# Attention weight turning moved from a DRAM round trip to on-chip copies, with the split-weight buffers re-divided to make room

A Trainium2 kernel in Tile, reviewed for correctness before it was run.

## The reference

~~~python
import math
import jax, jax.numpy as jnp
from jax import lax
import numpy as np
D_MODEL = 2048
BATCH = 1
SEQ = 512
DEPTH = 1
N_MIXERS = 4
PLE_DIM = 256
EPS = 1e-6
BLOCK = 128
SWA_HEADS = 32
SWA_KV_HEADS = 4
SWA_HEAD_DIM = 64
SWA_GROUP = SWA_HEADS // SWA_KV_HEADS
SWA_WIDTH = SWA_HEADS * SWA_HEAD_DIM
SWA_KV_WIDTH = SWA_KV_HEADS * SWA_HEAD_DIM
WINDOW = 128
REL_BUCKETS = 32
REL_MAX_DIST = 128
CONV_WIDTH = D_MODEL
CONV_TAPS = 3
SSM_WIDTH = D_MODEL
SSM_GROUP = 16
SSM_STATE = 64
SSM_GROUPS = SSM_WIDTH // SSM_GROUP
DT_MIN = 1e-3
DT_MAX = 1e-1
FOX_HEADS = 32
FOX_HEAD_DIM = 64
FOX_WIDTH = FOX_HEADS * FOX_HEAD_DIM
kernel_name = 'hybrid_swa_conv_s5_fox_trunk'
def n_layers_of(m):
    return len(range(m, DEPTH, N_MIXERS))
def rmsnorm(x, g):
    x32 = x.astype(jnp.float32)
    y = x32 * lax.rsqrt(jnp.mean(x32 * x32, axis=-1, keepdims=True) + EPS)
    return (y * g.astype(jnp.float32)).astype(x.dtype)
def t5_bucket(dist):
    max_exact = REL_BUCKETS // 2
    d = np.maximum(dist, 1).astype(np.float32)
    large = max_exact + (np.log(d / max_exact) / np.log(REL_MAX_DIST / max_exact) * (REL_BUCKETS - max_exact)).astype(np.int32)
    large = np.minimum(large, REL_BUCKETS - 1)
    return np.where(dist < max_exact, dist, large).astype(np.int32)
def swa_mixer(h, w_in, w_out, sinks, rel_bias):
    bsz, seq, _ = h.shape
    nb = seq // BLOCK
    q, k, v, gate = jnp.split(h @ w_in, [SWA_WIDTH, SWA_WIDTH + SWA_KV_WIDTH, SWA_WIDTH + 2 * SWA_KV_WIDTH], axis=-1)
    q = q.reshape(bsz, nb, BLOCK, SWA_KV_HEADS, SWA_GROUP, SWA_HEAD_DIM)
    k = k.reshape(bsz, nb, BLOCK, SWA_KV_HEADS, SWA_HEAD_DIM)
    v = v.reshape(bsz, nb, BLOCK, SWA_KV_HEADS, SWA_HEAD_DIM)
    prev = lambda t: jnp.concatenate([jnp.zeros_like(t[:, :1]), t[:, :-1]], axis=1)
    kb = jnp.concatenate([prev(k), k], axis=2)
    vb = jnp.concatenate([prev(v), v], axis=2)
    qi = np.arange(BLOCK)[:, None]
    kj = np.arange(2 * BLOCK)[None, :]
    dist = qi + BLOCK - kj
    band = (dist >= 0) & (dist < WINDOW)
    exists = (np.arange(nb)[:, None, None] * BLOCK - BLOCK + kj[None]) >= 0
    mask = jnp.asarray(band[None] & exists)[None, :, None, None]
    bucket = t5_bucket(np.clip(dist, 0, None))
    bias = rel_bias.astype(jnp.float32)[bucket]
    bias = bias.transpose(2, 0, 1).reshape(SWA_KV_HEADS, SWA_GROUP, BLOCK, 2 * BLOCK)
    scores = jnp.einsum('bnqhgd,bnjhd->bnhgqj', q, kb).astype(jnp.float32) * (SWA_HEAD_DIM ** -0.5) + bias
    scores = jnp.where(mask, scores, jnp.finfo(jnp.float32).min)
    sink = sinks.astype(jnp.float32).reshape(SWA_KV_HEADS, SWA_GROUP)[:, :, None, None]
    m = jnp.maximum(scores.max(axis=-1, keepdims=True), sink)
    e = jnp.exp(scores - m)
    probs = e / (e.sum(axis=-1, keepdims=True) + jnp.exp(sink - m))
    out = jnp.einsum('bnhgqj,bnjhd->bnqhgd', probs.astype(vb.dtype), vb).reshape(bsz, seq, SWA_WIDTH)
    return (out * jax.nn.silu(gate)) @ w_out
def conv_mixer(h, w_in, conv_kernel, w_out):
    seq = h.shape[1]
    bg, cg, u, gate = jnp.split(h @ w_in, 4, axis=-1)
    z = cg * u
    zp = jnp.pad(z, ((0, 0), (CONV_TAPS - 1, 0), (0, 0)))
    conv = zp[:, 0:seq] * conv_kernel[0]
    for tap in range(1, CONV_TAPS):
        conv = conv + zp[:, tap:tap + seq] * conv_kernel[tap]
    y = bg * conv
    return (y * jax.nn.silu(gate)) @ w_out
def _complex_linear_combine(left, right):
    a1r, a1i, b1r, b1i = left
    a2r, a2i, b2r, b2i = right
    return (a1r * a2r - a1i * a2i, a1r * a2i + a1i * a2r,
            a2r * b1r - a2i * b1i + b2r, a2r * b1i + a2i * b1r + b2i)
def ssm_mixer(h, w_in, lam_re, lam_im, log_dt, b_re, b_im, c_re, c_im, d_skip, w_glu, b_glu, w_out):
    f32 = jnp.float32
    bsz, seq, _ = h.shape
    u, gate = jnp.split(h @ w_in, 2, axis=-1)
    u32 = u.astype(f32)
    ug = u32.reshape(bsz, seq, SSM_GROUPS, SSM_GROUP)
    dt = jnp.exp(log_dt.astype(f32))[:, None]
    lr = lam_re.astype(f32)
    li = lam_im.astype(f32)
    mag = jnp.exp(lr * dt)
    ab_re = mag * jnp.cos(li * dt)
    ab_im = mag * jnp.sin(li * dt)
    den = lr * lr + li * li
    nr = ab_re - 1.0
    coef_re = ((nr * lr + ab_im * li) / den)[..., None]
    coef_im = ((ab_im * lr - nr * li) / den)[..., None]
    br = b_re.astype(f32)
    bi = b_im.astype(f32)
    bb_re = coef_re * br - coef_im * bi
    bb_im = coef_re * bi + coef_im * br
    bu_re = jnp.einsum('bsgc,gnc->bsgn', ug, bb_re)
    bu_im = jnp.einsum('bsgc,gnc->bsgn', ug, bb_im)
    a_re = jnp.broadcast_to(ab_re[None, None], (1, seq, SSM_GROUPS, SSM_STATE))
    a_im = jnp.broadcast_to(ab_im[None, None], (1, seq, SSM_GROUPS, SSM_STATE))
    _, _, s_re, s_im = lax.associative_scan(_complex_linear_combine, (a_re, a_im, bu_re, bu_im), axis=1)
    y = jnp.einsum('bsgn,gcn->bsgc', s_re, c_re.astype(f32)) - jnp.einsum('bsgn,gcn->bsgc', s_im, c_im.astype(f32))
    y = y.reshape(bsz, seq, SSM_WIDTH) + d_skip.astype(f32) * u32
    y = jax.nn.gelu(y)
    ga, gb = jnp.split(y @ w_glu.astype(f32) + b_glu.astype(f32), 2, axis=-1)
    y = (ga * jax.nn.sigmoid(gb)).astype(h.dtype)
    return (y * jax.nn.silu(gate)) @ w_out
def fox_mixer(h, w_in, w_fg, b_fg, w_out):
    f32 = jnp.float32
    bsz, seq, _ = h.shape
    nb = seq // BLOCK
    q, k, v, gate = jnp.split(h @ w_in, 4, axis=-1)
    q = q.reshape(bsz, nb, BLOCK, FOX_HEADS, FOX_HEAD_DIM).transpose(1, 0, 2, 3, 4)
    k = k.reshape(bsz, seq, FOX_HEADS, FOX_HEAD_DIM)
    v = v.reshape(bsz, seq, FOX_HEADS, FOX_HEAD_DIM)
    log_f = jax.nn.log_sigmoid((h @ w_fg).astype(f32) + b_fg.astype(f32))
    csum = jnp.cumsum(log_f, axis=1)
    c_keys = csum.transpose(0, 2, 1)[:, :, None, :]
    c_q = csum.reshape(bsz, nb, BLOCK, FOX_HEADS).transpose(1, 0, 3, 2)
    kpos = jnp.arange(seq)
    neg = jnp.finfo(f32).min
    def block(args):
        n, qn, cn = args
        s = jnp.einsum('bqhd,bkhd->bhqk', qn, k).astype(f32) * (FOX_HEAD_DIM ** -0.5)
        s = s + cn[..., None] - c_keys
        qpos = n * BLOCK + jnp.arange(BLOCK)
        s = jnp.where(kpos[None, :] <= qpos[:, None], s, neg)
        pr = jax.nn.softmax(s, axis=-1)
        return jnp.einsum('bhqk,bkhd->bqhd', pr.astype(v.dtype), v)
    out = lax.map(block, (jnp.arange(nb), q, c_q))
    out = out.transpose(1, 0, 2, 3, 4).reshape(bsz, seq, FOX_WIDTH)
    return (out * jax.nn.silu(gate)) @ w_out
def setup_inputs(seed: int = 0) -> dict:
    key = jax.random.key(seed)
    ks = iter(jax.random.split(key, 40))
    f32 = jnp.float32
    nrm = lambda shape, scale: jax.random.normal(next(ks), shape, f32) * scale
    na, nc, ns, nf = (n_layers_of(m) for m in range(N_MIXERS))
    return {
        'x': nrm((BATCH, SEQ, D_MODEL), 1.0),
        'p': nrm((DEPTH, BATCH, SEQ, PLE_DIM), 1.0),
        'norm_g': 1.0 + nrm((DEPTH, D_MODEL), 0.01),
        'final_g': 1.0 + nrm((D_MODEL,), 0.01),
        'rel_bias': nrm((REL_BUCKETS, SWA_HEADS), 0.5),
        'swa_w_in': nrm((na, D_MODEL, 2 * SWA_WIDTH + 2 * SWA_KV_WIDTH), D_MODEL ** -0.5),
        'swa_w_out': nrm((na, SWA_WIDTH, D_MODEL), SWA_WIDTH ** -0.5),
        'swa_sinks': nrm((na, SWA_HEADS), 1.0),
        'conv_w_in': nrm((nc, D_MODEL, 4 * CONV_WIDTH), D_MODEL ** -0.5),
        'conv_kernel': nrm((nc, CONV_TAPS, CONV_WIDTH), CONV_TAPS ** -0.5),
        'conv_w_out': nrm((nc, CONV_WIDTH, D_MODEL), CONV_WIDTH ** -0.5),
        'ssm_w_in': nrm((ns, D_MODEL, 2 * SSM_WIDTH), D_MODEL ** -0.5),
        'ssm_lam_re': -0.5 + nrm((ns, SSM_GROUPS, SSM_STATE), 0.01),
        'ssm_lam_im': jnp.broadcast_to(math.pi * jnp.arange(SSM_STATE, dtype=f32), (ns, SSM_GROUPS, SSM_STATE)) + nrm((ns, SSM_GROUPS, SSM_STATE), 0.01),
        'ssm_log_dt': jax.random.uniform(next(ks), (ns, SSM_GROUPS), f32, math.log(DT_MIN), math.log(DT_MAX)),
        'ssm_b_re': nrm((ns, SSM_GROUPS, SSM_STATE, SSM_GROUP), (2 * SSM_GROUP) ** -0.5),
        'ssm_b_im': nrm((ns, SSM_GROUPS, SSM_STATE, SSM_GROUP), (2 * SSM_GROUP) ** -0.5),
        'ssm_c_re': nrm((ns, SSM_GROUPS, SSM_GROUP, SSM_STATE), SSM_STATE ** -0.5),
        'ssm_c_im': nrm((ns, SSM_GROUPS, SSM_GROUP, SSM_STATE), SSM_STATE ** -0.5),
        'ssm_d': nrm((ns, SSM_WIDTH), 1.0),
        'ssm_w_glu': nrm((ns, SSM_WIDTH, 2 * SSM_WIDTH), SSM_WIDTH ** -0.5),
        'ssm_b_glu': nrm((ns, 2 * SSM_WIDTH), 0.01),
        'ssm_w_out': nrm((ns, SSM_WIDTH, D_MODEL), SSM_WIDTH ** -0.5),
        'fox_w_in': nrm((nf, D_MODEL, 4 * FOX_WIDTH), D_MODEL ** -0.5),
        'fox_w_fg': nrm((nf, D_MODEL, FOX_HEADS), D_MODEL ** -0.5),
        'fox_b_fg': jax.random.uniform(next(ks), (nf, FOX_HEADS), f32, 1.0, 5.0),
        'fox_w_out': nrm((nf, FOX_WIDTH, D_MODEL), FOX_WIDTH ** -0.5),
        'ple_proj': nrm((DEPTH, PLE_DIM, D_MODEL), PLE_DIM ** -0.5),
        'ple_norm': 1.0 + nrm((DEPTH, D_MODEL), 0.01),
        'ple_gate': nrm((DEPTH, D_MODEL, D_MODEL), D_MODEL ** -0.5),
    }
def reference(x, p, norm_g, final_g, rel_bias, swa_w_in, swa_w_out, swa_sinks, conv_w_in, conv_kernel, conv_w_out, ssm_w_in, ssm_lam_re, ssm_lam_im, ssm_log_dt, ssm_b_re, ssm_b_im, ssm_c_re, ssm_c_im, ssm_d, ssm_w_glu, ssm_b_glu, ssm_w_out, fox_w_in, fox_w_fg, fox_b_fg, fox_w_out, ple_proj, ple_norm, ple_gate):
    for i in range(DEPTH):
        mixer, j = i % N_MIXERS, i // N_MIXERS
        hn = rmsnorm(x, norm_g[i])
        if mixer == 0:
            y = swa_mixer(hn, swa_w_in[j], swa_w_out[j], swa_sinks[j], rel_bias)
        elif mixer == 1:
            y = conv_mixer(hn, conv_w_in[j], conv_kernel[j], conv_w_out[j])
        elif mixer == 2:
            y = ssm_mixer(hn, ssm_w_in[j], ssm_lam_re[j], ssm_lam_im[j], ssm_log_dt[j], ssm_b_re[j], ssm_b_im[j], ssm_c_re[j], ssm_c_im[j], ssm_d[j], ssm_w_glu[j], ssm_b_glu[j], ssm_w_out[j])
        else:
            y = fox_mixer(hn, fox_w_in[j], fox_w_fg[j], fox_b_fg[j], fox_w_out[j])
        x = x + y
        emb = p[i] @ ple_proj[i]
        g = jax.nn.sigmoid(rmsnorm(x, ple_norm[i]) @ ple_gate[i])
        x = x + emb * g
    return rmsnorm(x, final_g)
_drawn_inputs = setup_inputs
def setup_inputs(seed=0):
    import zlib
    import numpy as np
    out = dict(_drawn_inputs(seed))
    spreads = {}
    factors = {'norm_g': 8.0,
     'final_g': 34.58,
     'swa_sinks': 50.597,
     'ple_norm': 64.0,
     'p': 3.715,
     'ple_proj': 3.718,
     'ple_gate': 5.561}
    for name, (base, spread) in spreads.items():
        noise = np.random.default_rng([zlib.crc32(name.encode()), seed]).standard_normal(out[name].shape)
        drawn = base * np.exp(spread * noise) if base else spread * noise
        out[name] = __import__('jax').numpy.asarray(drawn.astype(out[name].dtype))
    for name, factor in factors.items():
        out[name] = (out[name] * factor).astype(out[name].dtype)
    return out
~~~

## The kernel before

This version passed the check below.

Parts that the change does not touch are left out, as marked.

~~~python
from contextlib import ExitStack
from functools import partial as partial_of
import numpy as np
import concourse.bass as bass
import concourse.tile as tile
from concourse import mybir
from concourse._compat import with_exitstack
F32 = mybir.dt.float32
F32R = mybir.dt.float32r
AF = mybir.ActivationFunctionType
ALU = mybir.AluOpType
AX = mybir.AxisListType
PSUM = bass.MemoryType.PSUM
D = 2048
S = 512
P = 128
KC = D // P
NB = S // P
HEADS = 32
KVH = 4
HD = 64
PAIRS = HEADS // 2
TWOS = PAIRS // 2
HB = P // 2
UNITS = S // HB
QB = P // 4
KEYS = P + QB
BUCKETS = 32
MAX_DIST = 128
WINDOW = 128
PLE = 256
EPS = 1e-6
MASKED = -3.0e38
TOEP = 384
WARM = 24
XW = S + 1 + 768
# ... lines 37 to 45 left out
def trunk_kernel(ctx: ExitStack, tc: tile.TileContext, a: dict):
    nc = tc.nc
    def pool(name, bufs=1, **kw):
        return ctx.enter_context(tc.tile_pool(name=name, bufs=bufs, **kw))
# ... lines 50 to 53 left out
    others = {"s": banks_s.enter_context(tc.tile_pool(name="psum_s", bufs=2, space=PSUM))}
    pn = const.tile([P, KC], F32, name="pn")
    whole = pool("whole", bufs=4)
    wpool = pool("wpool", bufs=3)
    acts = pool("acts", bufs=KC // 2)
    mid = ExitStack()
    more = mid.enter_context(tc.tile_pool(name="more", bufs=KC // 2))
    def quarter(name):
        return whole.tile([P, 4, S], F32, tag="quarter", name=name)
    def bank(name, tag):
        return others.get(tag, psum).tile([P, 512], F32, tag=tag, name=name)
    WE = 1024
    class Weights:
        def __init__(self, ahead):
            self.srcs, self.ahead, self.raw, self.made = [], ahead, [], []
            self.todo, self.asked, self.apart = [], 0, False
        def add(self, src):
            self.srcs.append(src)
        def load(self, upto):
            for i in range(len(self.raw), upto):
                self.raw.append(wpool.tile([P, WE], F32, tag="wraw", name=f"wraw{i}"))
                nc.sync.dma_start(self.raw[i], self.srcs[i])
        def _make(self, i):
            self.load(min(i + 2, len(self.srcs)))
            raw = self.raw[i]
            hi = wpool.tile([P, WE], F32R, tag="whi", name=f"whi{i}")
            lo = wpool.tile([P, WE], F32R, tag="wlo", name=f"wlo{i}")
            nc.scalar.copy(hi, raw)
            nc.vector.tensor_sub(lo, raw, hi.bitcast(F32))
            self.made.append(tuple(t.rearrange("p (k c) -> p k c", k=8) for t in (hi, lo)))
        def get(self, i):
            while self.asked <= min(i + self.ahead, len(self.srcs) - 1):
                self.todo.append(partial_of(self._make, self.asked))
                self.asked += 1
            while self.todo and not (self.apart and i < len(self.made)):
                self.todo.pop(0)()
            return self.made[i]
    W = Weights(ahead=2)
    def mm3(ps, sh, sl, mh, ml, first, last, more=False):
        nc.tensor.matmul(ps, sh, mh, start=first, stop=False, skip_group_check=more)
        nc.tensor.matmul(ps, sh, ml, start=False, stop=False, skip_group_check=more)
        nc.tensor.matmul(ps, sl, mh, start=False, stop=last, skip_group_check=more)
    sinkb = const.tile([P, TWOS], F32, name="sinkb")
    warm = const.tile([P, 1], F32, tag="one", name="warm")
    nc.vector.memset(warm, 1.0)
    nc.scalar.activation(warm, warm, AF.Sqrt)
    ones = nc.const_aps.tensor(1.0, [P, P], mybir.dt.bfloat16)
    warm_ps = bank("warm_ps", "o")
    for _ in range(WARM):
        nc.tensor.matmul(warm_ps[:, :P], ones, ones, start=True, stop=True)
    xh, xl = [], []
    q_ps = {t: bank(f"qps{t}", "p") for t in range(2)}
    blank = quarter("blank")[:, 0, : P // 2]
    nc.vector.memset(blank, 0.0)
    zeros = blank.bitcast(mybir.dt.bfloat16)
    row_of_ones = nc.const_aps.tensor(1.0, [P, S], mybir.dt.bfloat16)
    for t in range(2):
        nc.tensor.matmul(q_ps[t], zeros, row_of_ones, start=True, stop=False, skip_group_check=True)
    kt_ps = [bank(f"ktps{t}", "s") for t in range(2)]
    v_ps = [bank(f"vps{t}", "ttoo"[t]) for t in range(NB)]
    rstd1 = const.tile([P, NB], F32, name="rstd1")
    ssq1 = const.tile([P, NB], F32, tag="sums", name="ssq1")
# ... lines 116 to 118 left out
    def rsqrt_mean(out, ssq, n, nm):
        w = out.shape[-1]
        of = nm if w == 1 else "r"
        ms, rt, y, t = (
            const.tile([P, 1 if w == 1 else NB], F32, tag=f"{v}_{of}", name=f"{v}_{nm}")[:, :w]
# ... lines 124 to 141 left out
    for kind, c in kinds:
        for n in range(2):
            W.add(a["w_gate_in" if kind == "g" else "w_q"][c][:, n * WE : (n + 1) * WE])
    kvq = mid.enter_context(tc.tile_pool(name="kvq", bufs=1))
    rb = kvq.tile([P, S], F32, name="rb")
    pre = ExitStack()
    start_pool = pre.enter_context(tc.tile_pool(name="start", bufs=3))
    front = ExitStack()
    for k in range(KC):
# ... lines 151 to 156 left out
        both = start_pool.tile([P, 2 * 768], F32R, tag="w0s", name=f"w0s{k}")
# ... lines 158 to 163 left out
        xw = start_pool.tile([P, XW], F32, tag="xw", name=f"xw{k}")
        parts = {0: (0, 2 * half + 1, XW), 1: (0, 3 * half + 1, XW)}.get(k, (0, XW))
        for c0, c1 in zip(parts, parts[1:]):
            nc.sync.dma_start(xw[:, c0:c1], a["first"][k][:, c0:c1])
        xr = xw[:, : 2 * (2 * half + 1)].rearrange("p (n c) -> p n c", n=2)[:, :, :half]
        g1 = xw[:, half : half + 1]
        w_at = {512: half + 1, 0: 3 * half + 1, 256: 4 * half + 1}
        room = acts if k < KC // 2 else more
        h = room.tile([P, S], F32R, tag="ah", name=f"xh{k}")
        l = room.tile([P, S], F32R, tag="al", name=f"xl{k}")
# ... lines 174 to 180 left out
        def weights(c, n, cast):
            src = xw[:, w_at[c] : w_at[c] + n]
            to, rest = part_of(high_at, c, n), part_of(low_at, c) if n == 256 else two_of(low_at)[:, ::-1]
            cast(to, src)
            if n > 256:
                src, to = src.rearrange("p (n c) -> p n c", n=2), two_of(high_at)
            nc.vector.tensor_sub(rest, src, to.bitcast(F32))
        if k == 0:
            first, second = slice(0, 1), slice(1, 2)
# ... lines 190 to 224 left out
        for t in range(2):
            mm3(kt_ps[t], kh[t], kl[t], h, l, f, e)
        for part in "hl" if f else "lh":
            for t in range(NB):
                c = slice(t * P, (t + 1) * P)
                if part == "h":
                    nc.tensor.matmul(v_ps[t], h[:, c], part_of(high_at, 256, 512), start=f, stop=e, skip_group_check=True)
                else:
# ... lines 233 to 235 left out
        if 3 <= k < 3 + NB:
            t = k - 3
            xn = quarter(f"xn{t}").rearrange("p k t -> p (k t)")
            nc.sync.dma_start(xn, a["x"][t * P : (t + 1) * P, :])
            nc.scalar.activation(xn, xn, AF.Square, accum_out=ssq1[:, t : t + 1])
        if k == 9:
# ... lines 242 to 251 left out
    Q = {}
    def evac_q(c, ps, to=None):
        to = ps if to is None else to
        d, u = divmod(c, 2)
        if u == 0:
            Q[d] = kvq.tile([P, S // QB, 4, QB], F32R, tag="q", name=f"q{d}", bufs=2)
# ... lines 258 to 279 left out
    both_kt = kvq.tile([P, 2, S], F32, name="kt")
    kt = [both_kt[:, t] for t in range(2)]
    K = {}
    def make_key(h):
        t, e = divmod(h, 2)
        k = K[h] = kvq.tile([P, S // QB, 2, QB], F32R, tag="k", name=f"k{h}", bufs=2)
        same = slice(64 * e, 64 * e + 64)
        def part(low):
            src = kt[t][same].rearrange("p (j k) -> p j k", k=QB)
            for o in (slice(0, 64), slice(64, 128)):
                if low:
                    nc.vector.tensor_sub(k[o, :, 1], src, k[same, :, 0].bitcast(F32))
                else:
                    nc.scalar.copy(k[o, :, 0], src)
        return partial_of(part, False), partial_of(part, True)
    heads = lambda v: v.rearrange("p (h d) -> p h d", h=KVH)
    V = [kvq.tile([P, KVH, 2, HD], F32R, name=f"V{t}") for t in range(NB)]
    def split(dst, v):
        return (
            lambda: nc.scalar.copy(dst[:, :, 0, :], heads(v)),
            lambda: nc.vector.tensor_sub(dst[:, :, 1, :], heads(v), dst[:, :, 0, :].bitcast(F32)),
        )
    nc.vector.tensor_mul(kt[0], kt_ps[0], rb)
    for part in make_key(0):
        part()
    nc.vector.tensor_mul(kt[1], kt_ps[1], rb)
    full = quarter("values").rearrange("p k (t c) -> p (k t) c", t=2)
    values = [full[:, t] for t in range(NB)]
    for t in range(NB):
# ... lines 309 to 311 left out
        )
    for part in split(V[0], values[0]):
        part()
    relb, tvec = misc[:HEADS, 1, :BUCKETS], misc[:HEADS, 2, :TOEP]
    nc.gpsimd.dma_start(relb, a["rel"])
    nc.gpsimd.memset(tvec, MASKED)
    exact = BUCKETS // 2
    bk = bucket_of(np.arange(WINDOW))
    nc.gpsimd.tensor_copy(tvec[:, P - 1 : P - 1 + exact], relb[:, :exact])
    for b in range(exact, BUCKETS):
        d = np.nonzero(bk == b)[0]
        if len(d):
            lo, n = P - 1 + int(d.min()), len(d)
            nc.gpsimd.tensor_copy(tvec[:, lo : lo + n], relb[:, b : b + 1].to_broadcast([HEADS, n]))
    tdram = tc.dram_tile([HEADS, TOEP], F32, name="tdram")
    nc.gpsimd.dma_start(tdram, tvec)
    pre.close()
    banks_s.close()
    spsum = mid.enter_context(tc.tile_pool(name="psum_w", bufs=1, space=PSUM))
    operands = mid.enter_context(tc.tile_pool(name="operands", bufs=1, reuse_waits="tile"))
    apool = mid.enter_context(tc.tile_pool(name="attn", bufs=1, reuse_waits="tile"))
    U, T, PT, O, gates, biases = {}, {}, {}, {}, {}, {}
    DV = operands.tile([P, NB - 1, 2, KVH * 2 * HD], F32R, name="DV")
    twice = operands.tile([P, KVH * 2 * HD], F32R, name="twice")
    def spread_first():
        src = V[0][:HB].rearrange("p h l d -> p (h l d)").bitcast(F32)
        for o in range(2):
            nc.sync.dma_start(twice[HB * o : HB * o + HB].bitcast(F32), src)
    diffs = {}
    def make_diff(n):
# ... lines 342 to 345 left out
        lower, upper = slice(0, HB), slice(HB, P)
        nc.gpsimd.tensor_sub(v[lower], values[n][lower], values[n - 1][lower])
        nc.gpsimd.tensor_sub(v[upper], values[n - 1][upper], values[n][upper])
        dst = diffs["all"][:, (n - 1) * S : n * S].bitcast(F32R)
        diffs[n] = split(dst.rearrange("p (h l d) -> p h l d", h=KVH, l=2), v)
    def spread_diff(n):
        src = diffs["all"][:, (n - 1) * S : n * S]
        for b in range(2):
            for o in range(2):
                nc.sync.dma_start(DV[HB * o : HB * o + HB, n - 1, b].bitcast(F32), src[HB * b : HB * b + HB])
    def first_chores(i, step):
        if step == 0 and i < NB - 1:
            make_diff(i + 1)
        if step == 0 and i == 1:
            spread_first()
        if step and 1 <= i < NB:
            diffs[i][step - 1]()
        if step == 2 and 1 <= i - 1 < NB:
            spread_diff(i - 1)
        if step and 1 <= i - 2 < NB:
            split(V[i - 2], values[i - 2])[step - 1]()
    def load_bias(d):
        biases[d] = apool.tile([P, KEYS], F32, tag="bias", name=f"bias{d}", bufs=2)
        for h in range(4):
            src = bass.AP(
                tensor=tdram.tensor, offset=tdram.offset + (4 * d + h) * TOEP + P - QB, ap=[[1, QB], [1, KEYS]]
            )
            nc.sync.dma_start(biases[d][QB * h : QB * h + QB], src)
    def scores(i):
        d, g = divmod(i, UNITS)
        if g == 4 and d + 1 < TWOS:
            load_bias(d + 1)
        of_keys = K[d // 2].rearrange("p j l k -> p (j l k)")
        s_ps = spsum.tile([P, 2, S], F32, tag="w", name=f"s{i}")
        number = [min(2 * g + u + 1, 5) * QB for u in range(2)]
        for u in range(2):
            first, n = max(2 * g + u - 4, 0), number[u]
            st = Q[d][:, 2 * g + u].rearrange("p h q -> p (h q)")
            nc.tensor.matmul(s_ps[:, u, : 2 * n], st, of_keys[:, first * 2 * QB : (first * QB + n) * 2], start=True, stop=True)
        W = KEYS + 2
        t = apool.tile([P, 2, W], F32, tag="t", name=f"t{i}", bufs=3)
# ... lines 387 to 389 left out
        def by_block(out, u, n):
            of = s_ps[:, u, : 2 * n].rearrange("p (j l k) -> p l j k", l=2, k=QB)
            return out.rearrange("p (j k) -> p j k", k=QB), of[:, 0], of[:, 1]
        late = QB if g >= 2 else 0
        seen = [t[:, 0, 0 : P + 1], t[:, 1, 1 + late : P + 2 + late] if late else t[:, 1, 0 : P + 1]]
        near = P if g else HB
# ... lines 396 to 398 left out
        pr = [t[:, u, 1 + late * u : 1 + late * u + near] for u in range(2)]
        nc.gpsimd.tensor_copy(two(0, W + W - 1 if late else W, 1), sinkb[:, d : d + 1].unsqueeze(1).to_broadcast([P, 2, 1]))
        for u, n in enumerate(number):
            if n < near:
                nc.gpsimd.memset(t[:, u, 1 + n : 1 + near], MASKED)
        yield
        bias = biases[d][:, ::-1]
        if g < 2:
            for u, n in enumerate(number):
                blocks_of, high, low = by_block(t[:, u, 1 : 1 + n], u, n)
                nc.vector.tensor_add(blocks_of, high, bias[:, KEYS - n :].rearrange("p (j k) -> p j k", k=QB))
            for u, n in enumerate(number):
                blocks_of, high, low = by_block(t[:, u, 1 : 1 + n], u, n)
                nc.vector.tensor_add(blocks_of, low, blocks_of)
        else:
            x = t[:, :, 1 : 1 + KEYS].rearrange("p u (j k) -> p u j k", k=QB)
            of = s_ps[:, :, : 2 * KEYS].rearrange("p u (j l k) -> p u l j k", l=2, k=QB)
            spread = bias.rearrange("p (j k) -> p j k", k=QB).unsqueeze(1).to_broadcast([P, 2, KEYS // QB, QB])
            nc.vector.tensor_add(x, of[:, :, 0], spread)
            nc.vector.tensor_add(x, of[:, :, 1], x)
            nc.vector.tensor_max(two(1, W + P, QB), t[:, :, 1 : 1 + QB], t[:, :, 1 + P : 1 + KEYS])
        sm = apool.tile([P, 24], F32, tag="sm", name=f"sm{i}", bufs=4)
        nc.vector.tensor_reduce(sm[:, 0:2], both, axis=AX.X, op=ALU.max, negate=True)
        yield
        for u in range(2):
            su = seen[u]
            nc.scalar.activation(su, su, AF.Exp, bias=sm[:, u : u + 1], accum_out=sm[:, 2 + u : 3 + u])
        yield
        nc.vector.reciprocal(sm[:, 4:6], sm[:, 2:4])
        yield
        for u in range(2):
            nc.scalar.mul(pr[u], pr[u], sm[:, 4 + u : 5 + u])
        yield
        a, v = divmod(i, 2)
        if not v:
            T[a] = operands.tile([P, 512], F32, tag="turned", name=f"turned{a}", bufs=2)
        to = T[a].rearrange("p (j v u q) -> p v u j q", j=4, v=2, u=2)[:, v]
        for u in range(2):
            out, src = to[:, u], pr[u].rearrange("p (j q) -> p j q", q=QB)
            if g == 0:
                out = to[:, 1, 2 * u : 2 * u + 2]
            if late and (g + u) % 2:
                out, src = (w.rearrange("p (x y) q -> p x y q", x=2) for w in (out, src))
                out = out[:, ::-1]
            nc.vector.transpose(out, src)
    apart_of, back = {}, {}
    def within(v, a):
        return v[:, :, QB if a % (UNITS // 2) == 0 else 0 :]
    def send(a):
        apart_of[a] = tc.dram_tile([P, 512], F32, name=f"turned_of{a}")
        nc.scalar.dma_start(*(within(v.rearrange("p (j x) -> p j x", j=4), a) for v in (apart_of[a], T.pop(a))))
    def fetch(a):
        back[a] = operands.tile([P, 512], F32, tag="back", name=f"back{a}", bufs=2)
        src = apart_of.pop(a).rearrange("(h k) (j x) -> j k h x", h=4, j=4)
        for j in range(4):
            to = back[a][QB * j : QB * j + QB].rearrange("p (h x) -> p h x", h=4)
            nc.sync.dma_start(within(to, a), within(src[j], a))
    def turn(i):
        g = i % UNITS
        a, v = divmod(i, 2)
        src = back[a].rearrange("p (h v x) -> p v h x", h=4, v=2)[:, v]
        r = operands.tile([P, 2, 256], F32R, tag="r", name=f"r{i}", bufs=2)
        if g == 0:
            rh, rl = (r[:, l].rearrange("p (h u q) -> p u h q", h=4, u=2) for l in range(2))
            src = src[:, :, QB:]
            lower, upper = slice(0, HB), slice(HB, P)
            nc.scalar.copy(rh[lower, 0], src[lower])
            nc.scalar.copy(rl[upper, 1], src[upper])
            nc.vector.tensor_sub(rh[upper, 0], src[lower], rh[lower, 0].bitcast(F32))
            nc.vector.tensor_sub(rh[upper, 1], src[upper], rl[upper, 1].bitcast(F32))
            nc.scalar.copy(rh[lower, 1], rl[upper, 1].bitcast(F32))
        else:
            rh, rl = (r[:, l].rearrange("p (h x) -> p h x", h=4) for l in range(2))
            nc.scalar.copy(rh, src)
            nc.vector.tensor_sub(rl, src, rh.bitcast(F32))
        yield
        own = None
        if g >= 2:
            own = operands.tile([P, 2, 256], F32R, tag="own", name=f"own{i}", bufs=2)
            rows = slice(0, P) if g % 2 else slice(0, HB)
            flat = lambda v: v[rows].rearrange("p l (u q) -> p (l u) q", q=HB)
            sign = -1 if g % 2 else 1
            nc.gpsimd.affine_select(
                out=flat(own), in_=flat(r).bitcast(F32), pattern=[[0, 8], [sign, HB]], compare_op=ALU.is_ge, fill=0.0,
                base=-HB - 1 if g % 2 else 0, channel_multiplier=-sign,
# ... lines 484 to 491 left out
    def weigh(i):
        d, g = divmod(i, UNITS)
        n, b = divmod(g, 2)
        kv = d // 2
        r, own = PT.pop(i)
        if g == 0:
            U[d] = both_kt if d == 6 else apool.tile([P, 2, S], F32, tag="u", name=f"u{d}", bufs=2)
# ... lines 499 to 505 left out
        for low in range(2 if g else 0):
            nc.tensor.matmul(out, first, r[:, low], start=low == 0, stop=own is None and low == 1)
        if own is not None:
            nc.tensor.matmul(
# ... lines 510 to 512 left out
        if b:
            dst = U[d][:, :, n * P : (n + 1) * P].rearrange("p u (b q) -> p b u q", b=2)
            lower, upper = slice(0, 64), slice(64, 128)
            tmp = apool.tile([P, 2, 2, HB], F32, tag="tmp", name=f"tmp_{i}", bufs=1)
            for e, (o, x) in enumerate(((lower, upper), (upper, lower))):
                nc.scalar.copy(tmp[o], ops[x, :, :, e, :])
            for e, o in enumerate((lower, upper)):
                nc.vector.tensor_add(dst[o], ops[o, :, :, e, :], tmp[o])
        if g == UNITS - 1:
            for c in (2 * d, 2 * d + 1):
                weighed.add(c)
# ... lines 524 to 532 left out
    def open_gate(c, ps):
# ... lines 534 to 539 left out
        return (
            lambda: nc.vector.tensor_mul(x, ps, rb),
            lambda: nc.scalar.activation(ps, x, AF.Tanh, scale=0.5),
            opened,
        )
# ... lines 545 to 547 left out
    ORDER_OUT, ORDER_PLE = (1, 7, 6, 5, 3, 2, 4), (1, 7, 2, 6, 5, 3, 4)
# ... lines 549 to 552 left out
    SUMS = [("w_out", 7), ("w_out", 5), ("w_out", 6), ("w_out", 4), ("ple_gate", 7), ("ple_gate", 5)]
    BASE = {7: (1, 2), 5: (1, 1), 6: 7, 4: 6}
    MORE = {7: (2, 2), 5: (1, 2), 6: (1, 1), 4: (2, 1)}
    for nm, p in SUMS:
        for jj in range(2):
            for m in range(4):
                t = summed[nm, p, jj, m] = tc.dram_tile([P, WE], F32, name=f"{nm}_{p}_{jj}_{m}")
                copies.append((t, block(nm, *BASE[p], jj, m) if p in (7, 5) else summed[nm, BASE[p], jj, m]))
                adds.append((t, block(nm, *MORE[p], jj, m)))
    for m in range(4):
        summed["ple_gate", 6, 1, m] = tc.dram_tile([P, WE], F32, name=f"ple_gate_6_1_{m}")
    SUM_STEPS = 2 * len(copies) + 6
    SUMS_EARLY = 16
    def sum_weights(i):
        if i % 2 == 0 and i // 2 < len(copies):
            nc.sync.dma_start(*copies[i // 2])
        elif i % 2 == 1 and 0 <= i // 2 - 3 < len(adds):
            nc.gpsimd.dma_start(*adds[i // 2 - 3], accum_op=ALU.add, max_dma_last_dim=8192)
    class Pieces:
        def __init__(self):
# ... lines 573 to 575 left out
        def _prepare(self, i):
            kind, src, key = self.specs[i]
            if kind in ("grow", "again"):
                t = self.grown[key]
                if kind == "grow":
                    nc.gpsimd.dma_start(t, src, accum_op=ALU.add)
                else:
                    nc.gpsimd.dma_start(t, src)
            else:
                if kind == "seed":
                    t = self.grown[key] = rooms[0].tile([P, WE], F32, tag="grown", name=f"grown{i}", bufs=8)
                else:
                    self.raws += 1
                    if far_from <= i < far_to:
                        t = rooms[0].tile([P, WE], F32, tag="grown", name=f"braw{i}", bufs=8)
                    elif rooms and i >= far_to and self.raws % 4 == 0:
                        t = rooms[0].tile([P, WE], F32, tag="fourth", name=f"braw{i}")
                    else:
                        t = wpool.tile([P, WE], F32, tag="wraw", name=f"braw{i}")
                nc.sync.dma_start(t, src)
            self.base[i] = t
        def _split(self, i):
            raw = self.base.pop(i)
            hi = wpool.tile([P, WE], F32R, tag="whi", name=f"bhi{i}")
            lo = wpool.tile([P, WE], F32R, tag="wlo", name=f"blo{i}")
            n = raw.shape[-1]
            nc.scalar.copy(hi[:, :n], raw)
            nc.vector.tensor_sub(lo[:, :n], raw, hi[:, :n].bitcast(F32))
            self.made[i] = tuple([t[:, :512], t[:, 512:]] for t in (hi, lo))
        def split_last(self, k, hi, lo):
            i = len(self.specs) - 8 + k
            raw = self.base.pop(i)
            nc.scalar.copy(hi, raw)
            nc.vector.tensor_sub(lo, raw, hi.bitcast(F32))
            self.made[i] = tuple([t[:, :512], t[:, 512:]] for t in (hi, lo))
        done = raws = 0
        def ahead(self, i):
            last = len(self.specs) - 9
            for n in range(max(i, 0), min(i + 6, last) + 1):
                kind = self.specs[n][0]
                if n not in self.base and n >= self.done and kind not in ("grow", "again", "emb") and (kind == "seed" or n <= i + (5 if far_from <= n < far_to else 4 if i >= far_to else 3)):
                    self._prepare(n)
            first = at_ple[ORDER_PLE[0], 0][0] - 4
            if first <= i < first + 4 and seeds[i - first] not in self.base:
                self._prepare(seeds[i - first])
            while self.done <= min(i + 2, last):
                self._split(self.done)
                self.done += 1
        def get(self, i):
            self.ahead(i)
            key = self.specs[i][2]
            if key is not None:
                n = next((n for n in range(i + 1, len(self.specs)) if self.specs[n][2] == key), None)
                if n is not None:
                    self.due.append((i + (2 if self.specs[i][0] == "seed" else 3), n))
                    self.due.sort()
            while self.due and self.due[0][0] <= i:
                self._prepare(self.due.pop(0)[1])
            return self.made.pop(i)
    B = Pieces()
    def add_stage(nm, order):
        at = {}
        for p in order:
            for jj in range(2):
                at[p, jj] = []
                for m in range(4):
# ... lines 642 to 647 left out
                    kind = "one" if p not in growing else "seed" if p == growing[0] else "grow"
                    if kind == "grow" and (nm, p, jj, m) in summed:
                        kind = "again"
                    B.add(kind, src, (nm, jj, m) if p in growing else None)
                    if nm == "w_out" and (p, jj, m) in EMBED_AT:
                        at.setdefault("embed", []).append(len(B.specs))
                        B.add("emb", None)
        return at
    EMBEDS = {
        (6, 1): [(1, 1)], (5, 0): [(5, 0)], (5, 1): [(5, 1)], (3, 0): [(3, 0)], (3, 1): [(3, 1)],
    }
    EMBED_AT = [
# ... lines 660 to 665 left out
    class Forms:
        def __init__(self, quarters, nm):
            self.q, self.nm, self.made = quarters, nm, {}
        def steps(self, p):
            self.made[p] = []
            for h in range(2):
# ... lines 672 to 681 left out
                for n in range(2):
                    v = src[:, 2 * n : 2 * n + 2]
                    fh = acts.tile([P, 2, 256], F32R, tag="ah", name=f"fh{self.nm}{p}_{h}{n}")
                    fl = acts.tile([P, 2, 256], F32R, tag="al", name=f"fl{self.nm}{p}_{h}{n}")
# ... lines 686 to 697 left out
    def projections():
        parts = {}
        for m, (kind, c) in enumerate(kinds):
            while any(v in chores for v in parts.get(m - 2, ())):
                chores.pop(0)()
            ps = bank(f"{kind}ps{c}", "p")
            for k in range(KC):
                if m == len(kinds) - 1 and k % 8 == 0:
                    B.ahead(k // 8 - 2)
                if m == len(kinds) - 1 and 2 <= k:
                    next(first_form, None)
                wh, wl = W.get(2 * m + k // 8)
                mm3(ps, wh[:, k % 8, :], wl[:, k % 8, :], xh[k], xl[k], k == 0, k == KC - 1)
                if k == KC - 1:
                    if kind == "g" and c % 4 == 0:
                        gates[c // 4] = quarter(f"gate{c // 4}")
                    parts[m] = (evac_q if kind == "q" else open_gate)(c, ps)
                    chores.extend(parts[m])
                yield
    proj = projections()
    load_bias(0)
    W.apart = True
    for n in range(KC):
        next(proj)
        if n % 4 == 3 and W.todo:
            W.todo.pop(0)()
    blocks = TWOS * UNITS
    def sums_in(i):
        if i == 0:
            return range(0, SUMS_EARLY, 2)
        if i < 4:
            return range(4 * i + 3, min(4 * i + 7, SUMS_EARLY), 2)
        n, of = SUM_STEPS - SUMS_EARLY, blocks
        return range(SUMS_EARLY + (i - 4) * n // of, SUMS_EARLY + (i - 3) * n // of)
    left = KC * (len(kinds) - 1)
    def some(of, n=1):
        for _ in range(min(n, len(of))):
            of.pop(0)()
    softmax = iter(())
    total = left
    turned = iter(())
    for i in range(blocks + 9):
        before, softmax = softmax, scores(i) if i < blocks else iter(())
        value = weigh(i - 9) if 9 <= i else iter(())
        next(value, None)
        next(softmax, None)
        next(turned, None)
        next(before, None)
        next(softmax, None)
        first_chores(i, 0)
        if i in (6, 20, 36):
            idle.extend(make_key(1 + i // 16))
        share = total * (i + 1) // (blocks + 8) - total * i // (blocks + 8) if i < blocks + 8 else 0
        left -= share
        for n in range(max(share, 6)):
            if n < share:
                next(proj)
            if n == 4 and i % 2 == 0 and 2 <= i <= blocks + 0:
                send((i - 2) // 2)
            if n == 2 and i % 2 == 0 and 4 <= i <= blocks + 2:
                fetch((i - 4) // 2)
            if n == 2:
                next(turned, None)
            if n == 1:
                next(before, None)
            if n == 2:
                next(value, None)
            if n == 0:
                some(W.todo)
            if n in (0, 4):
                first_chores(i, 1 + n // 4)
                some(chores or idle)
            if n == 2 and len(chores) > 1:
                some(chores)
            if n == 3:
                next(softmax, None)
            if n == 5:
                next(softmax, None)
            if n == 2:
                turned = turn(i - 7) if 7 <= i < blocks + 7 else iter(())
                next(turned, None)
        if i < blocks + 4:
            for n in sums_in(i):
                sum_weights(n)
# ... lines 782 to 790 left out
    x1s = late.tile([P, 4, NB, 512], F32, name="x1s")
    x1 = [x1s[:, j] for j in range(4)]
    ssq2 = const.tile([P, NB, 4], F32, name="ssq2")
    ssq3 = const.tile([P, NB, 5], F32, name="ssq3")
    chain = {}
    def banks(p, jj, nm):
        if p in (6, 5, 3):
            return chain[jj]
        tag = "sp"[jj] if p not in (7, 2) else "to"[jj]
        ps = [bank(f"{nm}{p}_{jj}_{tb}", tag) for tb in range(2)]
        if p == 1:
            chain[jj] = ps
        return ps
    later = []
    def some_later(parts):
        for _ in range(-(-len(later) // parts)):
            later.pop(0)()
    def unit(p, jj, at, forms, todo, between=lambda m, ps: None):
        ps = banks(p, jj, forms.nm)
        f = forms.made[p]
        first = p not in (6, 5, 3)
        for m in range(4):
            bh, bl = B.get(at[p, jj][m])
            for kk in range(2):
                k = 2 * m + kk
                fh, fl = f[m]
                for tb in range(2):
                    mm3(ps[tb], fh[:, kk, blk(tb)], fl[:, kk, blk(tb)], bh[kk], bl[kk], first and k == 0, k == 7, not first)
            some_later(4 - m)
            todo()
# ... lines 821 to 824 left out
    def partial(nm):
        return late.tile([P, 2, 2, 512], F32, tag="partial", name=nm, bufs=3)
# ... lines 827 to 830 left out
    ROOT_AT = (6, 0, 2), (6, 1, 0)
# ... lines 832 to 834 left out
    SQ = P // 4
    apart, gathered = {}, {}
    def turn_blocks(j, th):
# ... lines 838 to 840 left out
        else:
            t = late.tile([P, WE], F32, tag="e", name=f"blocks{j}_{th}", bufs=2)
        to = t.rearrange("p (a k t q) -> p t k a q", a=4, k=4, t=2)
        for tb in range(2):
            assert not missing[j, 2 * th + tb]
            src = x1[j][:, 2 * th + tb, :].rearrange("p (k a q) -> p k a q", k=4, a=4)
            nc.vector.transpose(to[:, tb], src)
        apart[j, th] = tc.dram_tile([P, WE], F32, name=f"apart{j}_{th}")
        nc.gpsimd.dma_start(apart[j, th], t)
    def gather_blocks(j, th):
        src = apart[j, th].rearrange("(b i) (a x) -> a i b x", b=4, a=4)
        room = s1[:, j % 2] if not th else s7[:, 0 if j == 1 else j % 2] if j != 0 else s2[:, 0]
        to = gathered[j, th] = room.rearrange("p n c -> p (n c)")
        for quad in range(4):
            nc.gpsimd.dma_start(to[SQ * quad : SQ * quad + SQ].rearrange("p (b x) -> p b x", b=4), src[quad])
    def scale_turned(j, th):
        if j not in hT:
            hT[j] = swapped[(j + 2) % 4] = quarter(f"hT{j}")
        src = gathered[j, th].rearrange("p (b k t q) -> p k b t q", b=4, k=4, t=2)
        for n in range(4):
            to = hT[j][:, n, th * 256 : th * 256 + 256].rearrange("p (t b q) -> p b t q", t=2, b=4)
            nc.scalar.mul(to, src[:, n], pn[:, 4 * j + n : 4 * j + n + 1])
    turns_at = {
        (2, 0, 0): [(turn_blocks, 2, 0)], (2, 0, 1): [(turn_blocks, 3, 0)],
# ... lines 865 to 874 left out
    def turns_due(at):
        for part, j, th in turns_at.get(at, ()):
            part(j, th)
    ple_forms = Forms(swapped, "g")
    ple_first = ple_forms.steps(1)
    missing = {(j, t): {(0, 0): 2, (1, 0): 3, (0, 1): 1, (1, 1): 2}[t // 2, j // 2] for j in range(4) for t in range(NB)}
    def add_to_x(j, t, sign, ps):
# ... lines 882 to 887 left out
        if not missing[j, t]:
            if j >= 2 and t >= 2:
                squares(t, j)
            else:
                squares_due.append(partial_of(squares, t, j))
    embeds = {
        (c, jj): tc.dram_tile([P, 2, 512], F32, name=f"embeds{c}_{jj}") for c in (1, 5, 3, 4) for jj in range(2)
    }
    class Embedding:
        def __init__(self, at):
            self.at, self.done = at, 0
            flat = lambda v: v.rearrange("p a b c -> p (a b c)")
            v1, v7 = flat(s1), flat(s7)
            self.b1, self.b4, self.b5 = v7[:, :512], v7[:, 512:WE], v7[:, WE:]
            self.b2, self.b3 = v1[:, :WE], v1[:, WE:]
            self.p = s2[:, 0]
            self.forms, self.X, self.temp = {}, {}, {}
# ... lines 905 to 907 left out
        def left(self):
            self.left_of = late.tile([P, 2, 512], F32, tag="spare", name="left_of")
# ... lines 910 to 946 left out
        def make_forms(self):
            r = self.p
            high, low = (late.tile([P, WE], F32R, tag="e", name=f"p_{v}", bufs=2) for v in ("high", "low"))
            rest = late.tile([P, D], F32R, tag="fg", name="p_rest")
# ... lines 951 to 982 left out
        def room(self, c):
            return late.tile([P, 2, 512], F32, tag="grown", name=f"made{c}_{self.done}", bufs=8)
        def keep(self, c, jj, fill, to=None):
            to = self.room(c) if to is None else to
            for tb in range(2):
# ... lines 988 to 1049 left out
    for n, p in enumerate(ORDER_OUT):
# ... lines 1051 to 1057 left out
        for jj in range(2):
            later.extend(held.pop(waiting.get((p, jj)), ()))
            calls = iter(range(4))
            def between(m, ps):
# ... lines 1062 to 1097 left out
    power = const.tile([P, NB], F32, name="power")
    nc.gpsimd.memset(power, -0.5)
    def power_of_mean(out, ssq, nm):
        w = out.shape[-1]
        ms = const.tile([P, NB], F32, tag="ms_r", name=f"ms_{nm}")[:, :w]
# ... lines 1103 to 1105 left out
    rstd2 = const.tile([P, NB], F32, name="rstd2")
    ss2 = const.tile([P, NB], F32, tag="sums", name="ss2")
    done = {t: 0 for t in range(NB)}
    embed_of = {}
    def load_embeds(c, jj):
        t = embed_of[c, jj] = late.tile([P, 2, 512], F32, tag="e", name=f"e{c}_{jj}", bufs=2)
# ... lines 1112 to 1192 left out
    def split_last(k):
# ... lines 1194 to 1196 left out
        lo = late.tile([P, WE], F32R, name=f"low{k}", **tag)
        B.split_last(k, rooms4[k // 2][:, k % 2 * WE : (k % 2 + 1) * WE], lo)
    for n, p in enumerate(ORDER_PLE[:-1]):
# ... lines 1200 to 1207 left out
        for jj in range(2):
            calls = iter(range(4))
            def todo():
# ... lines 1211 to 1222 left out
                if (p, jj, step) == (3, 1, 0):
                    fg = late.tile([P, D], F32, tag="fg", name="fg")
# ... lines 1225 to 1292 left out
    yn2 = const.tile([P, 3], F32, name="yn2")
    ssum = const.tile([P, 3], F32, name="ssum")
# ... lines 1295 to 1343 left out
    base, yn = (const.tile([P, 1], F32, name=f"{v}_3") for v in ("base", "yn"))
# ... lines 1345 to 1407 left out
def kernel(**inputs):
# ... lines 1409 to 1412 left out
    for name, v in laid_out(inputs).items():
        arrays[f"in_{name}"] = v
        aps[name] = nc.dram_tensor(f"in_{name}", v.shape, mybir.dt.from_np(v.dtype), kind="ExternalInput").ap()
    aps["out"] = nc.dram_tensor("out_0", (S, D), F32, kind="ExternalOutput").ap()
# ... lines 1417 to 1421 left out
~~~

## The change

The transposed softmax weights used to go to a DRAM tile and come back rearranged, two units at a time. The new version collects four units in one 1024-wide tile. It moves the twelve off-diagonal 32-partition blocks with SBUF-to-SBUF DMAs and copies the four diagonal blocks on GpSimd. The tile lives in the third buffer of the high and low weight halves, so the projections run with two buffers and look one piece ahead. The output stages get the third buffer back for every third piece.

~~~diff
--- before.py
+++ after.py
@@ -75,10 +75,9 @@
                 nc.sync.dma_start(self.raw[i], self.srcs[i])
         def _make(self, i):
             self.load(min(i + 2, len(self.srcs)))
             raw = self.raw[i]
-            hi = wpool.tile([P, WE], F32R, tag="whi", name=f"whi{i}")
-            lo = wpool.tile([P, WE], F32R, tag="wlo", name=f"wlo{i}")
+            hi, lo = (wpool.tile([P, WE], F32R, tag=f"w{v}", name=f"w{v}{i}", bufs=2) for v in ("hi", "lo"))
             nc.scalar.copy(hi, raw)
             nc.vector.tensor_sub(lo, raw, hi.bitcast(F32))
             self.made.append(tuple(t.rearrange("p (k c) -> p k c", k=8) for t in (hi, lo)))
         def get(self, i):
@@ -87,9 +86,9 @@
                 self.asked += 1
             while self.todo and not (self.apart and i < len(self.made)):
                 self.todo.pop(0)()
             return self.made[i]
-    W = Weights(ahead=2)
+    W = Weights(ahead=1)
     def mm3(ps, sh, sl, mh, ml, first, last, more=False):
         nc.tensor.matmul(ps, sh, mh, start=first, stop=False, skip_group_check=more)
         nc.tensor.matmul(ps, sh, ml, start=False, stop=False, skip_group_check=more)
         nc.tensor.matmul(ps, sl, mh, start=False, stop=last, skip_group_check=more)
@@ -428,36 +427,37 @@
         yield
         for u in range(2):
             nc.scalar.mul(pr[u], pr[u], sm[:, 4 + u : 5 + u])
         yield
-        a, v = divmod(i, 2)
+        a, v = divmod(i, 4)
         if not v:
-            T[a] = operands.tile([P, 512], F32, tag="turned", name=f"turned{a}", bufs=2)
-        to = T[a].rearrange("p (j v u q) -> p v u j q", j=4, v=2, u=2)[:, v]
+            T[a] = wpool.tile([P, WE], F32R, tag="third" + ("hi", "lo")[a % 2], name=f"turned{a}", bufs=1).bitcast(F32)
+        to = T[a].rearrange("p (j v u q) -> p v u j q", j=4, v=4, u=2)[:, v]
         for u in range(2):
             out, src = to[:, u], pr[u].rearrange("p (j q) -> p j q", q=QB)
             if g == 0:
                 out = to[:, 1, 2 * u : 2 * u + 2]
             if late and (g + u) % 2:
                 out, src = (w.rearrange("p (x y) q -> p x y q", x=2) for w in (out, src))
                 out = out[:, ::-1]
             nc.vector.transpose(out, src)
-    apart_of, back = {}, {}
-    def within(v, a):
-        return v[:, :, QB if a % (UNITS // 2) == 0 else 0 :]
-    def send(a):
-        apart_of[a] = tc.dram_tile([P, 512], F32, name=f"turned_of{a}")
-        nc.scalar.dma_start(*(within(v.rearrange("p (j x) -> p j x", j=4), a) for v in (apart_of[a], T.pop(a))))
-    def fetch(a):
-        back[a] = operands.tile([P, 512], F32, tag="back", name=f"back{a}", bufs=2)
-        src = apart_of.pop(a).rearrange("(h k) (j x) -> j k h x", h=4, j=4)
-        for j in range(4):
-            to = back[a][QB * j : QB * j + QB].rearrange("p (h x) -> p h x", h=4)
-            nc.sync.dma_start(within(to, a), within(src[j], a))
+    back = {}
+    def blocks_of(a):
+        back[a] = operands.tile([P, 1024], F32, tag="back", name=f"back{a}", bufs=2)
+        skip = QB if a % (UNITS // 4) == 0 else 0
+        part = lambda t, x, y: t[QB * x : QB * x + QB].rearrange("p (h x) -> p h x", h=4)[:, y, skip:]
+        return [(part(back[a], (h + by) % 4, h), part(T[a], h, (h + by) % 4)) for by in range(4) for h in range(4)]
+    def move(a):
+        parts = blocks_of(a)
+        for to, src in parts[4:]:
+            nc.sync.dma_start(to, src)
+        for to, src in parts[:4]:
+            nc.gpsimd.tensor_copy(to, src)
+        T.pop(a)
     def turn(i):
         g = i % UNITS
-        a, v = divmod(i, 2)
-        src = back[a].rearrange("p (h v x) -> p v h x", h=4, v=2)[:, v]
+        a, v = divmod(i, 4)
+        src = back[a].rearrange("p (h v x) -> p v h x", h=4, v=4)[:, v]
         r = operands.tile([P, 2, 256], F32R, tag="r", name=f"r{i}", bufs=2)
         if g == 0:
             rh, rl = (r[:, l].rearrange("p (h u q) -> p u h q", h=4, u=2) for l in range(2))
             src = src[:, :, QB:]
@@ -595,10 +595,10 @@
                 nc.sync.dma_start(t, src)
             self.base[i] = t
         def _split(self, i):
             raw = self.base.pop(i)
-            hi = wpool.tile([P, WE], F32R, tag="whi", name=f"bhi{i}")
-            lo = wpool.tile([P, WE], F32R, tag="wlo", name=f"blo{i}")
+            tag, bufs = ("third", 1) if i % 3 == 2 else ("w", 2)
+            hi, lo = (wpool.tile([P, WE], F32R, tag=tag + v, name=f"b{v}{i}", bufs=bufs) for v in ("hi", "lo"))
             n = raw.shape[-1]
             nc.scalar.copy(hi[:, :n], raw)
             nc.vector.tensor_sub(lo[:, :n], raw, hi[:, :n].bitcast(F32))
             self.made[i] = tuple([t[:, :512], t[:, 512:]] for t in (hi, lo))
@@ -751,12 +751,10 @@
         left -= share
         for n in range(max(share, 6)):
             if n < share:
                 next(proj)
-            if n == 4 and i % 2 == 0 and 2 <= i <= blocks + 0:
-                send((i - 2) // 2)
-            if n == 2 and i % 2 == 0 and 4 <= i <= blocks + 2:
-                fetch((i - 4) // 2)
+            if n == 1 and i % 4 == 1 and 5 <= i <= blocks + 1:
+                move((i - 5) // 4)
             if n == 2:
                 next(turned, None)
             if n == 1:
                 next(before, None)
~~~

## The check

The check is the build for the chip, then a run in the instruction-level simulator with its race detector on. The run must end, and the outputs must be finite and agree with the reference within bounds. The ways it can end:

A. it passes
B. a data race: two accesses to the same memory (SBUF, PSUM or DRAM) that nothing orders, a PSUM bank conflict among them
C. a semaphore race: a wait that different increments can meet, or an increment or clear that is not ordered with a wait and can change what the wait sees
D. deadlock or hang: instructions wait on each other for ever, whether the build finds the cycle, the simulator stops, or the run times out
E. NaN or inf turns up in an output or on the way
F. wrong values: finite, but they differ from the reference by more than the check allows
G. a read of memory that was never written or still holds another tile's data, or an access out of bounds
H. the build refuses the kernel: no space, an operand or instruction that the hardware rules do not allow, or a check of the builder such as low-precision accumulation
I. the chip stops the program with an error

## The review, before the run

**Block mapping.** `T[a]` is laid out `(j v u q)` with j=4, v=4, u=2, so q=32. Each j block is 256 wide. The old path gave `back[32j+k, h, x] = T[32h+k, j, x]`. The new pair is `part(back[a], (h + by) % 4, h)` and `part(T[a], h, (h + by) % 4)`, which is the same map with j=(h+by)%4. The 16 pairs cover every (j, h) once. The first four have j=h, so the GpSimd copies stay in their own partitions; the other 12 go by DMA. `turn` reads `(h v x)` with v=4 and x=64, which matches `(v u q)`.

**Unwritten bytes.** At g==0 the transposes write only `to[:, 1, ...]`, which leaves v=0, u=0 empty. That is x in 0..31 of every 256-wide block. `skip` is 32 when `a % 2 == 0`, exactly the tiles holding g==0. `turn` then reads `src[:, :, QB:]` for that unit. Nothing unwritten is read.

**Trip order.** The transposes of block b are emitted in iteration b+1 at n==1. `move(a)` runs at i=4a+5, after blocks 4a..4a+3 (iterations 4a+1..4a+4). It precedes that iteration's `next(before)`, which opens `T[a+1]` in the other tag. `T[a+2]` reuses the slot at 4a+9. `turn` reads `back[a]` in iterations 4a+7..4a+10, and `back[a+2]` is written at 4a+13. The last move is i=65, a=15. Every `T` entry exists when popped. Tile orders each reuse through the tile's accessors.

**Space.** `wpool` was 3+3+3 tiles of 4 KiB and is now 3+2+2+1+1, again 36 KiB. `operands` loses 4 KiB of `turned` and gains 4 KiB of `back`.

**Projection buffers.** With `ahead=1`, piece i+1 is made after `get(i)` and takes the slot of i-1, whose matmuls are already emitted. A step issues 6 or 7 projection steps and drains `W.todo` at n==0, so a piece is made before its 8-step turn. Otherwise `get` forces it.

**Hand-over to the output stage.** This place deserves the least trust. With m the last projection, `B.ahead(-2)` at k=0 writes `bhi0` into `whi` before piece 2m+1 is made. The two slots then hold piece 2m and `bhi0`. By the share arithmetic (30 kinds, so 464 steps over 72 iterations) `_make(2m+1)` is emitted after k=3. It must wait for matmul k=7 to free piece 2m. Those matmuls need only piece 2m, `xh`, `xl` and their bank, and by the same arithmetic no `weigh` matmul comes between k=3 and k=7 on PE, so there is no cycle.

`bhi1`, emitted at k=8, waits for k=15 or for `bhi0`'s use in the output unit. The k=15 matmuls do not depend on `bhi1`, and the `weigh` matmuls ahead of them on PE use operands emitted before it. `wraw` holds raw 2m+1, `braw0` and `braw1`; `braw2` takes `braw0`'s slot. This costs a stall and does not deadlock.

**Output stage.** Pieces with `i % 3 == 2` use `third`; the others alternate over two slots. Each piece therefore waits for piece i-3, as in the three-slot ring. `bhi2` comes after the last `move`.

**Operands and dtypes.** `T[a]` is an F32R tile bitcast to F32 and `back` is F32, so the sync DMAs cast nothing, which HWDGE requires (the Trainium skill, "DMA: Bandwidth & Descriptors"). SBUF-to-SBUF sync DMAs already occur in `spread_diff`. GpSimd touches SBUF only, at partitions 0, 32, 64 and 96. The transposes keep their shape; only the j stride changes.

**Names.** `blocks_of` inside `scores` is a local and does not shadow the new function that `move` calls.

**Numerics.** The data path only copies, so values are unchanged.

**Left open.** An elided line could use `whi` with the default three buffers, or drop `back` at v==1. Nothing shown suggests either.

Chances: A 83%, B 2%, C 1%, D 6%, E 1%, F 2%, G 2%, H 3%, I 0%.

Forecast: A.

## The result

The version passed the check.

## An earlier try

An earlier version of this change deadlocked:

~~~text
DeadlockException: Deadlock detected!
Tile whi12_1453 (needed by I-1455, InstTensorCopy from kernel.py::80) is waiting for a slot of tag 'whi' of pool 'wpool' (bufs=2); all of that tag's slots are held by whi10_1329, whi11_1383.
Tile wraw15_1628 (needed by I-1629, InstDMACopy from kernel.py::75) is waiting for a slot of tag 'wraw' of pool 'wpool' (bufs=3); all of that tag's slots are held by wraw12_1381, wraw13_1451, wraw14_1566.
If the tiles on a line above must be live at the same time, raise bufs= for their tag or give some of them another tag.
  line 1415, in kernel: with tile.TileContext(nc) as tc, tc.manual_schedule(engines={mybir.EngineType.PE}):
~~~

From that version to this one:

~~~diff
--- before.py
+++ after.py
@@ -81,19 +81,19 @@
             nc.vector.tensor_sub(lo, raw, hi.bitcast(F32))
             self.made.append(tuple(t.rearrange("p (k c) -> p k c", k=8) for t in (hi, lo)))
         def get(self, i):
             while self.asked <= min(i + self.ahead, len(self.srcs) - 1):
                 self.todo.append(partial_of(self._make, self.asked))
                 self.asked += 1
             while self.todo and not (self.apart and i < len(self.made)):
                 self.todo.pop(0)()
             return self.made[i]
-    W = Weights(ahead=2)
+    W = Weights(ahead=1)
     def mm3(ps, sh, sl, mh, ml, first, last, more=False):
         nc.tensor.matmul(ps, sh, mh, start=first, stop=False, skip_group_check=more)
         nc.tensor.matmul(ps, sh, ml, start=False, stop=False, skip_group_check=more)
         nc.tensor.matmul(ps, sl, mh, start=False, stop=last, skip_group_check=more)
     sinkb = const.tile([P, TWOS], F32, name="sinkb")
     warm = const.tile([P, 1], F32, tag="one", name="warm")
     nc.vector.memset(warm, 1.0)
     nc.scalar.activation(warm, warm, AF.Sqrt)
     ones = nc.const_aps.tensor(1.0, [P, P], mybir.dt.bfloat16)
~~~

## Which parts matter

Each of these was run through the same check:

- the change without its part at lines 432 to 435 (from `a, v = divmod(i, 2)`) of the kernel before: was refused by the build ("AssertionError: in_.size() = 3072, out.size() = 7168 in_.shape = (32, 96), out.shape = (32, 224) /   line 1416, in kernel: trunk_kernel(tc, aps) /   line 756, in trunk_kernel: move((i - 5) // 4)")
- the change without its part at lines 599 to 600 (from `hi = wpool.tile([P, WE], F32R, tag="whi", name=f"bhi{i}")`) of the kernel before: was refused by the build ("AssertionError: In a pool, same tags must have the same bufs, align_bytes and offset, but bufs 3 != 2 or align_bytes 32 != 32 or offset None != None for whi /   line 754, in trunk_kernel: next(proj) /   line 706, in projections: B.ahead(k // 8 - 2)")

## Why

**Two buffers and a look-ahead of one.** `get(i)` queues pieces up to `i + self.ahead`. With `W = Weights(ahead=1)` it queues `_make(i + 1)`, and the tags `whi` and `wlo` have two slots. In the main run of projections, piece i+1 therefore takes the slot of piece i-1. All matmuls on piece i-1 stand earlier in the code than that write, so the wait points backwards.

The earlier try decides this place, because it differed in one line, `ahead=2`, and deadlocked. There `get(10)` queued `_make(12)` at the first of piece 10's eight steps. An iteration emits six or seven projection steps (counting 30 kinds, as below) and takes one entry from `W.todo` at n == 0. So `_make(12)` was emitted after the first reader of `whi10` and before its last one.

In code order, then, the waiter (the first write of `whi12`) stood ahead of the holder's remaining matmuls. The report shows that wait: `whi12` wants a slot held by `whi10` and `whi11`. The second line of the report follows from it. `_make(14)` loads `wraw15`, which wants a slot of `wraw12`, and `wraw12` is not free until piece 12 has been split.

The kernel before had three buffers with `ahead=2`, and piece i+2 again took the slot of piece i-1. Both passing versions keep the look-ahead one below the slot count.

The report does not name the instruction that closed the cycle. Waiting on a later reader is not always fatal: by the same count the first writes of `whi10` and `whi11` in that try also stood ahead of remaining matmuls on pieces 8 and 9, and the report shows both with their slots. The next place shows it too.

**Hand-over to the output stage.** `B.ahead(k // 8 - 2)` at k == 0 emits `bhi0` before the last projection's second piece. That piece then waits for the first piece's later matmuls, and `bhi1`, emitted at k == 8, waits for later matmuls too. In neither case do the matmuls waited for need the tile that waits for them, and the version passed.

The order inside the tag matters here. Taking 30 kinds, which is inferred because the list is not printed, the last projection starts at n == 4 of i = 69. Its second piece is then made at n == 0 of i = 70, after k == 3. Had it come only at k == 8, `B.ahead` would have put `bhi1` in front of it. Both slots would then have gone to tiles read only after that piece's matmuls (not run).

**The turned tile and its move.** The last write to `T[a]` is emitted in iteration 4a+4 at n == 1. `move(a)` runs in iteration 4a+5, before that iteration's `next(before, None)` opens `T[a+1]`. `turn` first reads `back[a]` in iteration 4a+7. One trip earlier, `move` would stand before the last block's transposes, and its `T.pop(a)` would leave them no `T[a]` to write (not run).

**Sizes.** Without the `T` part, the build refused a copy of shape (32, 96) into (32, 224). Those are 128-32 and 256-32 columns, so the four-unit `back` needs the four-unit `T`.

**The empty corner.** Blocks with g == 0 write only `to[:, 1, ...]`. `skip` is `QB` when `a % (UNITS // 4) == 0`, that is for every even a, and those are the tiles that hold g == 0. Keeping the old `UNITS // 2` would have copied unwritten bytes for a = 2, 6, 10 and 14 (not run).

**Shared tags.** Without the `_split` part, the build refused `bufs 3 != 2` for `whi`. The output stage therefore had to change with `_make`. Pieces with `i % 3 == 2` use `third`, and `bhi2` is first emitted in the output stage, after the last `move` at i = 65.

## On a chip

The pass says nothing of speed: `move` issues twelve small DMAs per four units where `send` and `fetch` issued ten, and the Trainium skill's "DMA: Bandwidth & Descriptors" puts a nearly fixed cost of about 2 µs on each DMA. Whether that, the shorter look-ahead and the waits at the hand-over cost time on a chip rests on nothing shown.

## The review in hindsight

The forecast was right. The step that decided it was "With `ahead=1`, piece i+1 is made after `get(i)` and takes the slot of i-1, whose matmuls are already emitted." That is the line on which the earlier try and this version part. The review also put its doubt in the right kind of place, slot waits on `whi`, and worked the hand-over out with numbers.

One flaw is real. "Otherwise `get` forces it" treats the forced make as a safe fallback. At the last projection `B.ahead` comes before `W.get` at k == 8, so a forced make would come after `bhi1` in the tag and could find no slot. The review's own count, "emitted after k=3", is what keeps that from happening, and it did not say so.

The open question about an elided line using `whi` with three buffers had an answer in the builder: one of the runs with a part left out shows that it refuses different `bufs` for one tag.

## What to carry to other kernels

When a change takes a slot from a tag, recount the look-ahead that feeds it: here two slots with a look-ahead of two deadlocked, and with one passed. For each new tile, find the tile whose slot it takes and ask whether that tile's last reader stands before or after it in the code. Change every use of a shared tag together, since the builder refuses differing `bufs`, and resize both ends of a copy together.
